# A change to a kernel

A Trainium2 kernel in raw Bass. Each change is traced through the code before it is run; then its result is given, and at the end why.

## The inputs

From the reference program:

~~~python
D_MODEL = 1024
BATCH = 1
SEQ = 512
DEPTH = 2
D_MIX = D_MODEL
SSD_HEADS = 8
SSD_HEAD_DIM = 64
SSD_WIDTH = SSD_HEADS * SSD_HEAD_DIM
SSD_GROUPS = 2
SSD_STATE = 128
SSD_CONV = 4
SSD_CHUNK = 128
SSD_CONV_DIM = SSD_WIDTH + 2 * SSD_GROUPS * SSD_STATE
MLA_HEADS = 4
MLA_Q_LORA = 256
MLA_KV_LORA = 128
MLA_NOPE = 64
MLA_ROPE = 32
MLA_V = 64
MLA_QK = MLA_NOPE + MLA_ROPE
MLA_WIDTH = MLA_HEADS * MLA_V
ROPE_BASE = 10000.0
MOBA_HEADS = 4
MOBA_HEAD_DIM = 64
MOBA_WIDTH = MOBA_HEADS * MOBA_HEAD_DIM
MOBA_BLOCK = 256
MOBA_TOPK = 3
Q_BLOCK = 128
REL_BUCKETS = 32
REL_MAX_DIST = 128
N_EXPERTS = 16
N_EXPERT_GROUPS = 4
EXPERTS_PER_GROUP = N_EXPERTS // N_EXPERT_GROUPS
TOPK_GROUPS = 1
TOPK_EXPERTS = 2
D_EXPERT = 512
EPS = 1e-6
IN_SIZES = (SSD_WIDTH, SSD_CONV_DIM, SSD_HEADS, MLA_Q_LORA, MLA_KV_LORA, MLA_ROPE, MOBA_WIDTH, MOBA_WIDTH, MOBA_WIDTH)
N_IN = sum(IN_SIZES)
kernel_name = "hybrid_ssd_mla_moba_moe_block"
~~~

The reference program's inputs, by name, type and shape:

~~~text
x: float32 [1, 512, 1024]
c: float32 [1, 1024]
ada_w: float32 [2, 1024, 6144]
ada_b: float32 [2, 6144]
norm_mix_g: float32 [2, 1024]
norm_ffn_g: float32 [2, 1024]
w_in: float32 [2, 1024, 2728]
ssd_conv_w: float32 [2, 4, 1024]
ssd_conv_b: float32 [2, 1024]
ssd_dt_bias: float32 [2, 8]
ssd_a_log: float32 [2, 8]
ssd_d: float32 [2, 8]
ssd_norm_g: float32 [2, 512]
mla_q_norm_g: float32 [2, 256]
mla_w_uq: float32 [2, 256, 384]
mla_kv_norm_g: float32 [2, 128]
mla_w_ukv: float32 [2, 128, 512]
mla_q_gain: float32 [2, 96]
mla_k_gain: float32 [2, 96]
mla_out_g: float32 [2, 256]
moba_q_gain: float32 [2, 64]
moba_k_gain: float32 [2, 64]
moba_out_g: float32 [2, 256]
rel_bias: float32 [32, 4]
w_out: float32 [2, 1024, 1024]
router_w: float32 [1024, 16]
router_bias: float32 [16]
moe_w_gate: float32 [2, 16, 1024, 512]
moe_w_up: float32 [2, 16, 1024, 512]
moe_w_down: float32 [2, 16, 512, 1024]
~~~

## The kernel

This version passes the check below. Parts that the changes do not touch are left out, as marked.

~~~python
from contextlib import ExitStack
import numpy as np
import concourse.bass as bass
from concourse import mybir
F32 = mybir.dt.float32
F32R = mybir.dt.float32r
I32 = mybir.dt.int32
ACT = mybir.ActivationFunctionType
ALU = mybir.AluOpType
AX = mybir.AxisListType
P = 128
S, D, DEPTH = 512, 1024, 2
T = S // P
KD = D // P
NH, HP, NST = 8, 64, 128
NIN = 2728
MH, DQ, DN, DR, DV = 4, 96, 64, 32, 64
NE, DE = 16, 512
NOV = 7
NTL = NE + 1
NT = 24
# ... lines 22 to 25 left out
C_ID, C_TRI, C_NEG, C_STR, C_ONE, C_MASK = 0, 128, 256, 384, 512, 640
# ... lines 27 to 31 left out
C_N = C_HALF + 1
# ... lines 33 to 42 left out
    half = DR // 2
# ... lines 44 to 71 left out
        self.eng, self.sem, self.n = eng, sem, 0
# ... lines 73 to 76 left out
def trunk(nc, A, out, cpack, bucket_oh, relv, hf_rows, y_rows, mod_rows):
# ... lines 78 to 83 left out
    def sem(name):
        sems.append(ctx.enter_context(nc.semaphore(name)))
        return sems[-1]
    x = sb("x", [P, T, D])
    mod = sb("mod", [P, 6 * D])
    gain = sb("gain", [P, D])
    actT = sb("actT", [P, KD, S])
    cst = sb("cst", [P, C_N])
# ... lines 92 to 94 left out
    csil = sb("csil", [P, KD])
    prow = sb("prow", [64, P])
    pcol = sb("pcol", [P, 64])
    hpar = sb("hpar", [P, 3, NH])
    sml = sb("sml", [P, 1024])
    slot_idx = sb("slot_idx", [P, NT], I32)
    pos_i = sb("pos_i", [P, 2, T], I32)
    ctl = sb("ctl", [1, 1 + NOV], I32)
    turn_mark = sb("turn_mark", [1, 1], I32)
    ring = sb("ring", [P, 3, 4096])
    work = sb("work", [P, 20480])
# ... lines 106 to 109 left out
    def view(off, *dims, of=work):
        n = int(np.prod(dims))
        v = of[:, off:off + n]
        if len(dims) == 2:
            return v.rearrange("p (a b) -> p a b", a=dims[0])
        if len(dims) == 3:
            return v.rearrange("p (a b c) -> p a b c", a=dims[0], b=dims[1])
        return v
    proj = view(0, T, NPROJ)
    XB = 516
    xbcT = view(6816, 8, XB)
# ... lines 121 to 138 left out
    rtmp = ring[:, 2, 0:1280].rearrange("p (a b) -> p a b", a=4)
    sq = ring[:, 2, 1280:2816]
    sq_moba = view(18432, 1024)
    zeros = view(19968, 512)
# ... lines 143 to 149 stand in the diff
    def ada_rows(j):
        return biasm[:, j, :] if j < 2 else ada_late_rows
    def ada_row_of(m):
        return ada_rows(m // 4)[32 * (m % 4):32 * (m % 4) + 1, :]
    def h_row(base, t):
        return hfrow[:, t, :] if base else hrow[:, t % 2, :]
# ... lines 156 to 158 left out
    slots = [ring[:, n, :] for n in range(3)] + [view(4096 * n, 4096) for n in range(3)]
    xg = view(12288, 2, D)
    xeT = view(14336, KD, P)
# ... lines 162 to 168 stand in the diff
    hT3 = view(18432 + 384, P)
    xeT_r = view(14336, KD, P, of=work_r)
# ... lines 171 to 176 left out
    down_hi_last = [(0, 2, mod_r[:, 2048:4096]), (2, 3, mod_r[:, 4096:5120])]
    def down_high(e):
# ... lines 179 to 185 stand in the diff
        _, a0, _, buf = next(h for h in hi_parts if h[0] == j and h[1] <= k < h[2])
        return buf[:, 512 * (k - a0):512 * (k - a0) + 512]
    def sv(off, n):
        return sml[:, off:off + n]
    ss_x, rs_x = sv(0, 4), sv(4, 4)
# ... lines 191 to 209 left out
    w12 = route[:, 896:904].rearrange("p (a t) -> p a t", a=2)
# ... lines 211 to 223 left out
    ps = [ctx.enter_context(nc.psum_tensor(f"ps{n}", [P, 512], F32)) for n in range(8)]
# ... lines 225 to 229 left out
    stri = cst[:, C_STR:C_STR + P]
    ones = cst[:, C_ONE:C_ONE + P]
    epsc = cst[:, C_EPS:C_EPS + 1]
# ... lines 233 to 239 stand in the diff
    ada_late_ld = [sem(f"ada_late_piece{j}_loaded") for j in range(2)]
    ada_b_ld = sem("ada_bias_rows_loaded")
    ada_late_b_ld = sem("ada_late_bias_rows_loaded")
    ada_sm = sem("ada_products_added")
# ... lines 244 to 246 left out
    modb_ld = sem("mod_bias_loaded")
    bias_ld = sem("attention_bias_loaded")
    zero_wr = sem("further_rows_zeroed")
    slot_ld = [sem(f"slot{n}_loaded") for n in range(6)]
    vch = sem("vector_step")
    ach = sem("scalar_step")
    gch = sem("gpsimd_step")
    acc_ps = sem("acc_in_psum")
    win_ev = sem("w_in_block_out")
    wo_ev = sem("w_out_block_out")
    pcol_ps = sem("params_transposed")
    pcol_sb = sem("params_in_columns")
    xss = sem("x_squares_summed")
    g_used = sem("gain_used")
    hrow_dn = sem("h_row_done")
    h_ps = sem("h_transposed")
    h_ev = sem("h_columns_out")
    pads = sem("conv_pads_zeroed")
    hl_dn = sem("h_columns_low_done")
# ... lines 266 to 298 left out
    xrs = sem("x_rstd_done")
# ... lines 300 to 350 left out
    y_ps = sem("expert_out_in_psum")
# ... lines 352 to 366 left out
    cg = [sem(f"choices_gathered{n}") for n in range(T)]
# ... lines 368 to 434 stand in the diff
            a.activation(csil[:], ps[5][:, 0:KD], ACT.Silu).then_inc(ach, 1)
            for h in range(MH):
                a.wait_ge(acc_ps, h + 2)
                a.activation(bias_rows[:, h, 0:512], ps[h][:, :], ACT.Copy).then_inc(ach, 1)
# ... lines 439 to 448 stand in the diff
    def ada_added(m, half):
        return ada_sm, ADA_ADDS * m + (KD // 2) * (half + 1)
    def ada_piece(m, half):
# ... lines 452 to 458 stand in the diff
        return (layer, 4 + m) if m < NEARLY else ((layer + 1) % DEPTH, m - NEARLY)
    in_width = [min(512, NIN - 512 * b) for b in range(6)]
    groups = [("in", b, t) for b in IN_ORDER for t in range(T)] + [("out", b, t) for t in range(T) for b in range(2)]
# ... lines 462 to 465 left out
    def in_part(b, half):
        n, wd, i = RING["in", b], in_width[b], IN_ORDER.index(b)
        cols = slice(4 * wd * half, 4 * wd * (half + 1))
        return slots[n][:, cols], slots_r[n][:, cols], in_hi[2 * (i % 2) + half][:, 0:4 * wd]
    def out_part(b, half):
# ... lines 471 to 485 stand in the diff
        def at_layer(ap, names="a n"):
            return ap[bass.ds(L, 1)]
        with nc.Block() as block:
            def load_in(engine, i):
                b, w = IN_ORDER[i], in_width[IN_ORDER[i]]
                src = A["w_in"][bass.ds(L, 1), :, 512 * b:512 * b + w].rearrange("l (k p) n -> p (l k) n", p=P)
                engine.dma_start(slots[RING["in", b]][:, 0:KD * w].rearrange("p (k n) -> p k n", k=KD), src
                                 ).then_inc(slot_ld[RING["in", b]], 16)
            @block.sync
            def _(sp):
                def load_out(b):
                    sp.wait_ge(*read_by_pe("in", IN_ORDER[4 + b]))
                    src = A["w_out"][bass.ds(L, 1), :, 512 * b:512 * b + 512].rearrange("l (k p) n -> p (l k) n", p=P)
# ... lines 499 to 512 left out
                def load_ada_bias(j, loaded):
                    layer, b = ada_block(4 * j, L)
                    src = A["ada_b"][bass.ds(layer, 1), 512 * b:512 * b + 2048].rearrange("l (r n) -> (l r) n", r=4)
                    sp.dma_start(ada_rows(j)[0:P:32, :], src).then_inc(loaded, 16)
                sp.wait_ge(pads, 1)
                rows = [(A["ssd_conv_w"][bass.ds(L, 1)].rearrange("l k (f p) -> (l k f) p", p=P), 0, 32, P),
                        (A["ssd_conv_b"][bass.ds(L, 1)].rearrange("l (f p) -> (l f) p", p=P), 32, 8, P),
                        (A["mla_q_norm_g"][bass.ds(L, 1)].rearrange("l (f p) -> (l f) p", p=P), 40, 2, P),
                        (A["mla_kv_norm_g"][bass.ds(L, 1)].rearrange("l (f p) -> (l f) p", p=P), 42, 1, P),
                        (A["ssd_norm_g"][bass.ds(L, 1)].rearrange("l (f p) -> (l f) p", p=P), 43, 4, P),
                        (A["mla_out_g"][bass.ds(L, 1)].rearrange("l (f p) -> (l f) p", p=P), 47, 2, P),
# ... lines 524 to 541 stand in the diff
                            sp.wait_ge(*ada_added((piece - 3) // 2, (piece - 3) % 2))
                        load_ada(m, half)
                sp.wait_ge(*ada_added(NEARLY - 1, 1))
                load_mla()
                load_out(0)
                sp.wait_ge(acc_ps, w_in_read)
                sp.wait_ge(row_st[0], 16)
                sp.wait_ge(row_st[1], 16)
                src = bass.AP(tensor=relv.tensor, offset=relv.offset + P - 1,
                              ap=[[MH * 640 - 1, P], [640, MH], [1, S]])
                sp.dma_start(biasm[:], src).then_inc(bias_ld, 16)
                sp.dma_start(mod[:, 2 * D:], mod_rows[bass.ds(L, 1), 2 * D:].broadcast_to([P, 4 * D])).then_inc(modb_ld, 16)
# ... lines 554 to 585 left out
                for e in range(2, NTL):
# ... lines 587 to 594 left out
                    if e >= 3:
                        sp.wait_ge(y_ps, 2 * (e - 3) + 2)
                        load_expert(3 * ((e - 1) % 2) + 2, 2, e - 1)
                sp.wait_ge(y_ps, 2 * (NTL - 3) + 2)
# ... lines 599 to 605 stand in the diff
                        sp.wait_ge(turn, i + 1)
                        eid = sp.value_load(ctl[0:1, bass.ds(i + 2, 1)], min_val=0, max_val=NE - 1)
                        for j, (w, k) in enumerate(((w_gate, KD), (w_up, KD), (w_down, 4))):
# ... lines 609 to 615 stand in the diff
                    if n >= 2:
                        kind = groups[n - 2][0]
                        pe.wait_ge({"in": win_ev, "out": wo_ev}[kind], out_before(n - 1, kind))
                def ada_total(m, bank):
# ... lines 620 to 622 left out
                    pe.matmul(bank[:, :], ones, ada_acc[m % 2], start=True, stop=True).then_inc(ada_ps, 1)
                def to_columns(t):
                    pe.wait_ge(hrow_dn, t + 1)
                    if t >= 2:
                        pe.wait_ge(hl_dn, 2 * (t - 1))
                    for j in range(2):
                        for k in range(4):
                            tr = pe.transpose(h_bank(0, t, j)[:, P * k:P * k + P],
                                              h_row(0, t)[:, P * (4 * j + k):P * (4 * j + k) + P], ident)
                        tr.then_inc(h_ps, 1)
# ... lines 633 to 641 left out
                def router(t):
                    pe.wait_ge(h_ev, 2 * (T + t + 1))
                    for k in range(KD):
                        mm = pe.matmul(ps[4][0:NE, P * t:P * t + P], rw[:, k, :], actT[:, k, P * t:P * t + P],
                                       start=k == 0, stop=k == KD - 1)
                    mm.then_inc(rt_ps, 1)
                def router_rows(t):
                    pe.wait_ge(rt_ex, t + 1)
                    pe.transpose(ps[5][:, NE * t:NE * t + NE], rt_cols, cst[0:NE, C_ID:C_ID + NE]).then_inc(rt_rows, 1)
# ... lines 651 to 670 stand in the diff
                                first_, last_ = k == 0 and m == 0, k == KD - 1 and m == 2
                                if b in (1, 2):
                                    mm = pe.matmul(ps[n % 2][:, :], w_[:, P * t:P * t + P], h_, start=first_, stop=last_)
# ... lines 674 to 679 stand in the diff
                pe.wait_ge(dta_dn, 1)
                pe.matmul(ps[2][:, 0:32], tri, dta, start=True, stop=True)
                pe.matmul(ps[2][:, 32:64], ones, dta, start=True, stop=True).then_inc(cum_ps, 1)
# ... lines 683 to 934 left out
                with pe.Fori(0, NOV - 1) as i:
                    with pe.If(nov > i + 1):
# ... lines 937 to 948 left out
                        mm.then_inc(ov_gu, 1)
# ... lines 950 to 955 left out
                        for b in range(2):
                            for k in range(4):
                                mm = pe.matmul(ps[6 + b][:, :], hT[:, k, :], w[:, k, 512 * b:512 * b + 512],
                                               start=k == 0, stop=k == 3)
                        mm.then_inc(ov_yp, 1)
            @block.scalar
# ... lines 962 to 977 stand in the diff
                def columns_out(base, t):
                    for j in range(2):
                        n = 2 * (base + t) + j
                        a.wait_ge(h_ps, n + 1)
# ... lines 982 to 1000 stand in the diff
                    p0 = 32 * (m % 4)
                    a.activation(ada_row_of(m), bank[p0:p0 + 1, :], ACT.Copy).then_inc(ada_row, 1)
                def dt_exp():
                    a.wait_ge(sp_u, 1)
                    a.activation(ex, au, ACT.Exp, scale=-1.0).then_inc(sp_e, 1)
                    a.wait_ge(par, 14 * 16)
                    a.activation(ealog, hpar[:, 1, :], ACT.Exp).then_inc(sp_e, 1)
                def latent_squares():
                    a.wait_ge(win_ev, 12)
                    a.wait_ge(silu_dn, 8)
                    for t in range(T):
                        if t:
                            a.wait_ge(c_ss, 2 * t)
                        a.activation(yt_sq[:, 0:256], proj[:, t, CQ0:CQ0 + 256], ACT.Square, accum_out=ss_c[:, t:t + 1]
# ... lines 1015 to 1042 stand in the diff
                            latent_squares()
                        if n == 18:
# ... lines 1045 to 1047 left out
                a.activation(cums, ps[2][:, 0:64], ACT.Copy).then_inc(cum_sb, 1)
# ... lines 1049 to 1214 left out
            def _(v):
# ... lines 1216 to 1219 left out
                def ada_add(m, k):
                    acc = ada_acc[m % 2]
                    if k == KD:
                        if m == 0:
                            v.wait_ge(ada_b_ld, 32)
                        if m == NEARLY:
                            v.wait_ge(ada_late_b_ld, 16)
                        row = slice(32 * (m % 4), 32 * (m % 4) + 1)
                        v.tensor_tensor(acc[row, :], acc[row, :], ada_row_of(m), ALU.add).then_inc(ada_sm, 1)
                        add.n += 1
                        return
                    buf, loaded, count = ada_piece(m, k // 4)
                    if k % 4 == 0:
                        v.wait_ge(loaded, count)
                    w = buf[:, 512 * (k % 4):512 * (k % 4) + 512]
                    if k:
                        add(v.scalar_tensor_tensor(acc, w, csil[:, k:k + 1], acc, ALU.mult, ALU.add))
                    else:
                        if m >= 2:
                            v.wait_ge(ada_ps, m - 1)
                        add(v.tensor_scalar(acc, w, csil[:, 0:1], None, ALU.mult))
                def ada_sum(m):
                    for k in range(KD + 1):
                        ada_add(m, k)
                v.memset(prow[:], 0.0).then_inc(pads, 1)
                def w_out_add(t, b):
# ... lines 1246 to 1252 left out
                    v.tensor_tensor(x_, x_, ws[:, n % 2, :], ALU.add).then_inc(wo_ev, 1)
                def h_low(t):
                    for j in range(2):
                        v.wait_ge(h_ev, 2 * t + j + 1)
                        v.tensor_tensor(hL[:, 4 * j:4 * j + 4, P * t:P * t + P],
                                        h_bank(0, t, j)[:, :].rearrange("p (k n) -> p k n", k=4),
                                        actT_r[:, 4 * j:4 * j + 4, P * t:P * t + P].bitcast(F32), ALU.subtract
                                        ).then_inc(hl_dn, 1)
                def in_weights_lo(i):
                    for half in range(2):
                        raw, lo, hi = in_part(IN_ORDER[i], half)
                        v.wait_ge(in_w_hi, 2 * i + half + 1)
# ... lines 1265 to 1285 stand in the diff
                    w_out_add(0, 0)
                    w_out_add(0, 1)
                    by_k = "p (q k) -> p k q"
                    for t in range(T):
                        if t < T - 1:
                            w_out_add(t + 1, 0)
                        v.wait_ge(wo_ev, 2 * t + 2)
                        if t:
                            v.wait_ge(hrow_dn, T + 2 * t)
                        step(v.tensor_tensor(h_scaled, x[:, t, :], g_, ALU.mult))
                        v.wait_ge(xrs, t + 2)
                        for j in range(2):
                            half = slice(4 * j, 4 * j + 4)
                            v.scalar_tensor_tensor(h_row(T, t).rearrange("p (k q) -> p k q", k=KD)[:, half, :],
                                                   h_scaled.rearrange(by_k, k=KD)[:, half, :], rs_x[:, t:t + 1],
                                                   mod[:, 3 * D:4 * D].rearrange(by_k, k=KD)[:, half, :],
# ... lines 1302 to 1316 stand in the diff
                    step(v.tensor_scalar(y_, xbcT[:, f, 3:3 + S], pcol[:, 24 + f:25 + f], pcol[:, 32 + f:33 + f],
                                         ALU.mult, ALU.add))
                    for k in (2, 1, 0):
                        ins = v.scalar_tensor_tensor(y_, xbcT[:, f, k:k + S], pcol[:, 8 * k + f:8 * k + f + 1], y_,
                                                     ALU.mult, ALU.add)
                        if k:
# ... lines 1323 to 1344 stand in the diff
                step(v.tensor_tensor(u3, proj[:, :, DT0:DT0 + NH], bc(hpar[:, 0:1, :], T, NH), ALU.add))
                v.scalar_tensor_tensor(au, u, -1.0, u, ALU.mult, ALU.max).then_inc(sp_u, 1)
                ada_sum(5)
# ... lines 1348 to 1663 left out
                v.wait_ge(y_ev, 2 * NTL)
                v.wait_ge(pos_dn, 2)
                nov = v.value_load(ctl[0:1, 0:1], min_val=0, max_val=NOV)
                with v.Fori(0, NOV - 1) as i:
                    with v.If(nov > i + 1):
                        v.wait_ge(ov_si, i + 1)
                        v.tensor_tensor(hid, ps[1][:, :], sg, ALU.mult).then_inc(ov_hd, 1)
# ... lines 1671 to 1682 stand in the diff
                def rstd(dst, src, width, done):
# ... lines 1684 to 1691 stand in the diff
                    dst = mod_rows[bass.ds(layer, 1), 512 * b:512 * b + 2048].rearrange("l (r n) -> (l r) n", r=4)
                    g.dma_start(dst, ada_rows(j)[0:P:32, :]).then_inc(row_st[j], 16)
# ... lines 1694 to 1792 left out
                g.wait_ge(yw[0], 16 * (NTL // 2 + 1))
                g.wait_ge(yw[1], 16 * (NTL // 2))
                g.wait_ge(pos_dn, 2)
                g.wait_ge(xt_ev, 2 * NTL)
                g.memset(turn_mark[:], 0).then_inc(turn, 1)
                nov = g.value_load(ctl[0:1, 0:1], min_val=0, max_val=NOV)
                for i in range(1, NOV):
                    with g.If(nov > i):
                        gather(xg[:, 1, :], slot_idx[:, NE + i:NE + i + 1], ov_g)
                        g.wait_ge(ov_ye, i)
# ... lines 1803 to 1822 stand in the diff
        "mla_k_gain", "mla_out_g", "moba_q_gain", "moba_k_gain", "moba_out_g", "rel_bias", "w_out", "router_w",
        "router_bias", "moe_w_gate", "moe_w_up", "moe_w_down"]
def kernel(**inputs):
# ... lines 1826 to 1833 left out
    cpack, bucket_oh = shape_constants()
# ... lines 1835 to 1838 left out
    relv = nc.dram_tensor("bias_by_distance", (P, MH, 640), F32, kind="Internal").ap()
    hf_rows = nc.dram_tensor("ffn_rows", (S, D), F32, kind="Internal").ap()
    y_rows = nc.dram_tensor("expert_rows", (P * NT, D), F32, kind="Internal").ap()
    mod_rows = nc.dram_tensor("modulation_rows", (DEPTH + 1, 6 * D), F32, kind="Internal").ap()
# ... lines 1843 to 1845 left out
~~~

## The check

Each version is built for the chip and then run in the instruction-level simulator with its race detector on. The run must end, and the outputs must be finite and agree with the reference within bounds. A version can fail by a data race, a semaphore race, a deadlock, NaN or inf, wrong values, a read of memory that it has not written, or a refusal by the build. The simulator fills memory that was never written with NaN and refuses most reads of bytes that still belong to an earlier tile.

## Change 1, to the kernel above

~~~diff
--- before.py
+++ after.py
@@ -143,7 +143,8 @@
     hrow = view(18432, 2, D)
     hfrow = view(12288, T, D)
     h_scaled = gain[:]
-    ada_bufs = [ring[:, 0, 0:2048], ring[:, 0, 2048:4096], view(18432, 2048)]
+    ada_bufs = [ring[:, 2, 0:2048], ring[:, 2, 2048:4096], view(18432, 2048)]
+    ada_late_bufs = [ring[:, 0, 0:2048], ring[:, 0, 2048:4096]]
     ada_acc = [gain[:, 512 * j:512 * j + 512] for j in range(2)]
     ada_late_rows = view(19968, 512)
     yt_sq = view(s0 + 6144, 512)
@@ -162,7 +163,9 @@
     sg = view(15360, 512)
     hid = view(15872, 512)
     ysb = view(16384, 2, D)
-    chosen = view(4096, 2 * T, D)
+    chosen = view(0, 2 * T, D)
+    square = view(17408, D)
+    x_scaled = gain[:]
     hT_r = view(18432, 3, P, of=work_r)
     hT_lo = view(19968, 3, P, of=work_r)
     hT = view(18432, 4, P)
@@ -179,7 +182,7 @@
         return down_hi_last if e == NTL - 1 else down_hi_parts
     hL = mod_r[:, 2048:6144].rearrange("p (k n) -> p k n", k=KD)
     in_hi = [view(s0 + 2048 * n, 2048, of=work_r) for n in range(3)] + [mod_r[:, 0:2048]]
-    IN_ORDER = (1, 2, 3, 0, 4, 5)
+    IN_ORDER = (3, 1, 2, 0, 4, 5)
     yL = view(6816, KD, S, of=work_r)
     out_hi = [mod_r[:, 0:2048]] + [view(n, 2048, of=work_r) for n in (17600, 0, 2048)]
     def hi_chunk(j, k):
@@ -233,7 +236,9 @@
     par = sem("small_params_loaded")
     gain_ld = sem("gain_loaded")
     next_ld = [sem(f"next_ada_block{b}_loaded") for b in range(4)]
-    next_b = sem("next_ada_bias_loaded")
+    next_b = sem("next_shift_scale_loaded")
+    next_in = sem("next_input_weights_loaded")
+    xg_dn = sem("x_scaled")
     next_ps = sem("next_ada_in_psum")
     next_ev = sem("next_ada_block_out")
     ada_ld = [sem(f"ada_piece{j}_loaded") for j in range(3)]
@@ -368,67 +373,98 @@
     cdn = sem("token_tile_combined")
     first, last = sems[0].num, sems[-1].num
     assert last - first == len(sems) - 1
-    ADA_AT_START = (0, 1, 2, 0)
+    ADA_AT_START = (3, 4, 5, 2)
     FURTHER = (4, 5, 2)
-    def first_ada(sp, layer, where, b0, b1):
-        for b in range(b0, b1):
-            if b == 3:
-                sp.wait_ge(next_ps, 1)
-            src = A["ada_w"][bass.ds(layer, 1), :, 512 * b:512 * b + 512].rearrange("l (k p) n -> p (l k) n", p=P)
-            sp.dma_start(slots[where[b]].rearrange("p (k n) -> p k n", k=KD), src).then_inc(next_ld[b], 16)
-    def first_ada_bias(sp, layer):
-        sp.dma_start(mod[:, 0:2 * D], A["ada_b"][bass.ds(layer, 1), 0:2 * D].broadcast_to([P, 2 * D])).then_inc(next_b, 16)
-    def first_ada_sums(pe, where, banks):
-        for b, bank in enumerate(banks):
-            pe.wait_ge(next_ld[b], 16)
-            w = slots[where[b]].rearrange("p (k n) -> p k n", k=KD)
-            for k in range(KD):
-                mm = pe.matmul(ps[bank][:, :], csil[:, k:k + 1].to_broadcast([P, P]), w[:, k, :],
-                               start=k == 0, stop=k == KD - 1)
-            mm.then_inc(next_ps, 1)
-    def first_ada_out(v, banks):
-        v.wait_ge(next_b, 16)
-        for b, bank in enumerate(banks):
-            v.wait_ge(next_ps, b + 1)
-            m_ = mod[:, 512 * b:512 * b + 512]
-            v.tensor_tensor(m_, ps[bank][:, :], m_, ALU.add).then_inc(next_ev, 1)
-    bias_rows = view(1024, MH, 640)
+    def first_ada(sp, b):
+        src = A["ada_w"][0:1, :, 512 * b:512 * b + 512].rearrange("l (k p) n -> p (l k) n", p=P)
+        sp.dma_start(slots[ADA_AT_START[b]].rearrange("p (k n) -> p k n", k=KD), src).then_inc(next_ld[b], 16)
+    def load_first_in(sp, layer, i):
+        b, w = IN_ORDER[i], min(512, NIN - 512 * IN_ORDER[i])
+        src = A["w_in"][bass.ds(layer, 1), :, 512 * b:512 * b + w].rearrange("l (k p) n -> p (l k) n", p=P)
+        sp.dma_start(slots[1 - i % 2][:, 0:KD * w].rearrange("p (k n) -> p k n", k=KD), src).then_inc(next_in, 16)
+    def load_mix_gain(sp, layer):
+        sp.dma_start(gain[:], A["norm_mix_g"][bass.ds(layer, 1)].broadcast_to([P, D])).then_inc(next_in, 16)
+    start_acc = [view(16384 + 512 * j, 512) for j in range(2)]
+    one_hot = work[0:33, 12288:12932]
+    bias_rows = view(13312, MH, 640)
     with nc.Block() as block:
         @block.sync
         def _(sp):
             sp.dma_start(cst[:], cpack).then_inc(par, 16)
-            sp.dma_start(work[0:33, 0:644], bucket_oh).then_inc(par, 16)
+            sp.dma_start(one_hot, bucket_oh).then_inc(slot_ld[2], 16)
+            sp.dma_start(prow[0:KD, :], A["c"].rearrange("a (k p) -> (a k) p", p=P)).then_inc(modb_ld, 16)
+            first_ada(sp, 0)
+            first_ada(sp, 1)
             sp.dma_start(sml[0:32, 0:4], A["rel_bias"]).then_inc(gain_ld, 16)
-            sp.dma_start(prow[0:KD, :], A["c"].rearrange("a (k p) -> (a k) p", p=P)).then_inc(modb_ld, 16)
-            first_ada(sp, 0, ADA_AT_START, 0, 3)
-            first_ada_bias(sp, 0)
+            sp.dma_start(mod[:, 0:2 * D], A["ada_b"][0:1, 0:2 * D].broadcast_to([P, 2 * D])).then_inc(next_b, 16)
+            first_ada(sp, 2)
             sp.dma_start(x[:], A["x"].rearrange("a (t p) d -> p (a t) d", p=P)).then_inc(slot_ld[0], 16)
+            first_ada(sp, 3)
+            load_mix_gain(sp, 0)
+            load_first_in(sp, 0, 0)
+            load_first_in(sp, 0, 1)
             sp.dma_start(rw[:], A["router_w"].rearrange("(p k) e -> p k e", p=P)).then_inc(slot_ld[0], 16)
             sp.dma_start(rbias[:], A["router_bias"].rearrange("(a e) -> a e", a=1).broadcast_to([P, NE])
                          ).then_inc(slot_ld[0], 16)
             sp.wait_ge(ach, 6)
             sp.dma_start(relv, bias_rows).then_inc(slot_ld[1], 16)
-            first_ada(sp, 0, ADA_AT_START, 3, 4)
             sp.wait_ge(slot_ld[1], 16)
             sp.wait_ge(slot_ld[0], 48)
+            sp.wait_ge(next_in, 48)
         @block.tensor
         def _(pe):
-            pe.wait_ge(par, 32)
+            def first_ada_block(b, bank):
+                pe.wait_ge(next_ld[b], 16)
+                w = slots[ADA_AT_START[b]].rearrange("p (k n) -> p k n", k=KD)
+                for k in range(KD):
+                    mm = pe.matmul(ps[bank][:, :], csil[:, k:k + 1].to_broadcast([P, P]), w[:, k, :],
+                                   start=k == 0, stop=k == KD - 1)
+                mm.then_inc(next_ps, 1)
+            def first_ada_total(j, bank):
+                pe.wait_ge(ada_sm, KD * (j + 1))
+                pe.matmul(ps[bank][:, :], ones, start_acc[j], start=True, stop=True).then_inc(next_ps, 1)
+            pe.wait_ge(par, 16)
             pe.wait_ge(modb_ld, 16)
             pe.transpose(ps[5][:, 0:KD], prow[0:KD, :], cst[0:KD, C_ID:C_ID + KD]).then_inc(acc_ps, 1)
+            pe.wait_ge(ach, 1)
+            first_ada_block(0, 6)
             pe.wait_ge(gain_ld, 16)
             pe.wait_ge(vch, 1)
             for h in range(MH):
                 w = sml[0:33, h:h + 1].to_broadcast([33, P])
-                pe.matmul(ps[h][:, :], w, work[0:33, 0:512], start=True, stop=True)
-                pe.matmul(ps[4][:, P * h:P * h + P], w, work[0:33, 512:640], start=True, stop=True).then_inc(acc_ps, 1)
+                pe.matmul(ps[h][:, :], w, one_hot[:, 0:512], start=True, stop=True)
+                pe.matmul(ps[4][:, P * h:P * h + P], w, one_hot[:, 512:640], start=True, stop=True).then_inc(acc_ps, 1)
+            first_ada_total(0, 7)
+            first_ada_block(2, 5)
             pe.wait_ge(ach, 3)
-            first_ada_sums(pe, ADA_AT_START, (6, 7, 0, 1))
+            first_ada_total(1, 0)
         @block.vector
         def _(v):
-            v.wait_ge(par, 32)
-            v.tensor_copy(sml[32:33, 0:4], work[32:33, 640:644]).then_inc(vch, 1)
-            first_ada_out(v, (6, 7, 0, 1))
+            def first_ada_sum(j, b):
+                acc, w = start_acc[j], slots[ADA_AT_START[b]].rearrange("p (k n) -> p k n", k=KD)
+                v.wait_ge(next_ld[b], 16)
+                for k in range(KD):
+                    if k:
+                        v.wait_ge(ada_sm, KD * j + k)
+                        ins = v.scalar_tensor_tensor(acc, w[:, k, :], csil[:, k:k + 1], acc, ALU.mult, ALU.add)
+                    else:
+                        ins = v.tensor_scalar(acc, w[:, 0, :], csil[:, 0:1], None, ALU.mult)
+                    ins.then_inc(ada_sm, 1)
+            def first_ada_out(n, b, bank):
+                v.wait_ge(next_ps, n + 1)
+                m_ = mod[:, 512 * b:512 * b + 512]
+                v.tensor_tensor(m_, ps[bank][:, :], m_, ALU.add).then_inc(next_ev, 1)
+            v.wait_ge(slot_ld[2], 16)
+            v.wait_ge(gain_ld, 16)
+            v.tensor_copy(sml[32:33, 0:4], work[32:33, 12928:12932]).then_inc(vch, 1)
+            v.wait_ge(ach, 1)
+            first_ada_sum(0, 1)
+            v.wait_ge(next_b, 16)
+            first_ada_out(0, 0, 6)
+            first_ada_out(1, 1, 7)
+            first_ada_sum(1, 3)
+            first_ada_out(2, 2, 5)
+            first_ada_out(3, 3, 0)
         @block.scalar
         def _(a):
             a.wait_ge(acc_ps, 1)
@@ -439,10 +475,10 @@
             a.activation(bias_rows[:, :, 512:640], ps[4][:, :].rearrange("p (h n) -> p h n", h=MH), ACT.Copy
                          ).then_inc(ach, 1)
     nc.all_engine_barrier(sems_to_clear=range(first, last + 1))
-    RING = {("in", b): 1 + i % 2 for i, b in enumerate(IN_ORDER)}
-    RING.update({("mla", 0): 0, ("out", 0): 1, ("out", 1): 2})
+    RING = {("in", b): 1 - i % 2 for i, b in enumerate(IN_ORDER)}
+    RING.update({("mla", 0): 2, ("out", 0): 1, ("out", 1): 2})
     NADA, NEARLY = 12, 8
-    ADA_AFTER = {4: 0, 8: 1, 12: 2, 13: 3, 14: 4, 16: 5, 18: 6, 20: 7}
+    ADA_AFTER = {6: 0, 10: 1, 14: 2, 16: 3, 18: 4, 20: 5, 22: 6, 23: 7}
     ADA_LATE = {14: 8, 22: 9, 30: 10}
     ADA_ADDS = KD + 1
     HEADS = [4, 5, 6, 7, 0, 1, 2, 3]
@@ -452,7 +488,7 @@
         piece = 2 * m + half
         if m < NEARLY:
             return ada_bufs[piece % 3], ada_ld[piece % 3], 16 * (piece // 3 + 1)
-        return ada_bufs[half], ada_late_ld[half], 16 * (m - NEARLY + 1)
+        return ada_late_bufs[half], ada_late_ld[half], 16 * (m - NEARLY + 1)
     def ada_total_ready(m):
         return ada_sm, ADA_ADDS * (m + 1)
     def ada_block(m, layer):
@@ -471,15 +507,15 @@
         n, cols = RING["out", b], slice(2048 * half, 2048 * (half + 1))
         return slots[n][:, cols], slots_r[n][:, cols], out_hi[2 * b + half]
     def out_loaded(b):
-        return slot_ld[RING["out", b]], 16 * (len(IN_ORDER) // 2 + 1)
+        return slot_ld[RING["out", b]], 48
     def in_loaded(b):
-        return slot_ld[RING["in", b]], 16 * (IN_ORDER.index(b) // 2 + 1)
+        return slot_ld[RING["in", b]], 16 * (IN_ORDER.index(b) // 2)
     def out_before(n, kind):
         return sum(1 for g in groups[:n] if g[0] == kind)
     DQK = [DQ] * MH + [HP] * MH
     o_col = [CQ0 + DV * h for h in range(MH)] + [MQ0 + HP * h for h in range(MH)]
     y_col = [0, 128, 256, 384, CQ0, CQ0 + 128, MQ0, MQ0 + 128]
-    base_ld = [32 + 16, 64 + 16, 64 + 16]
+    base_ld = [32 + 16, 48 + 16, 48 + 16]
     def expert_loaded(e, odd, j):
         return slot_ld[3 * odd + j], 8 * (e + 1) if odd else 8 * e + base_ld[j]
     with nc.Fori(0, DEPTH) as L:
@@ -524,18 +560,17 @@
                         (A["moba_out_g"][bass.ds(L, 1)].rearrange("l (f p) -> (l f) p", p=P), 49, 2, P),
                         (A["mla_q_gain"][bass.ds(L, 1)], 51, 1, DQ), (A["mla_k_gain"][bass.ds(L, 1)], 52, 1, DQ),
                         (A["moba_q_gain"][bass.ds(L, 1)], 53, 1, HP), (A["moba_k_gain"][bass.ds(L, 1)], 54, 1, HP)]
-                sp.dma_start(gain[:], A["norm_mix_g"][bass.ds(L, 1)].broadcast_to([P, D])).then_inc(gain_ld, 16)
-                load_in(sp, 0)
                 for src, r0, nr, w in rows:
                     sp.dma_start(prow[r0:r0 + nr, 0:w], src).then_inc(par, 16)
                 for n, name in enumerate(("ssd_dt_bias", "ssd_a_log", "ssd_d")):
                     sp.dma_start(hpar[:, n, :], A[name][bass.ds(L, 1)].broadcast_to([P, NH])).then_inc(par, 16)
-                load_in(sp, 1)
                 load_ada_bias(0, ada_b_ld)
                 load_ada_bias(1, ada_b_ld)
                 for m in range(NEARLY):
                     for half in range(2):
                         piece = 2 * m + half
+                        if piece == 0:
+                            sp.wait_ge(hrow_dn, 3)
                         if piece == 2:
                             sp.wait_ge(h_ps, 2 * T)
                         if piece >= 3:
@@ -599,7 +634,15 @@
                 load_expert(2, 2, number)
                 sp.wait_ge(gu_ps, 2 * NTL)
                 sp.wait_ge(row_st[2], 16)
-                sp.dma_start(mod[:, 0:2 * D], mod_rows[bass.ds(L + 1, 1), 0:2 * D].broadcast_to([P, 2 * D])).then_inc(next_b, 16)
+                with sp.If(L < DEPTH - 1):
+                    sp.dma_start(mod[:, 0:2 * D], mod_rows[bass.ds(L + 1, 1), 0:2 * D].broadcast_to([P, 2 * D])
+                                 ).then_inc(next_b, 16)
+                    load_first_in(sp, (L + 1) % DEPTH, 0)
+                    load_first_in(sp, (L + 1) % DEPTH, 1)
+                    sp.wait_ge(y_ps, 2 * (NTL - 1))
+                    load_mix_gain(sp, (L + 1) % DEPTH)
+                    sp.wait_ge(next_b, 16)
+                    sp.wait_ge(next_in, 48)
                 nov = sp.value_load(ctl[0:1, 0:1], min_val=0, max_val=NOV)
                 with sp.Fori(0, NOV - 1) as i:
                     with sp.If(nov > i + 1):
@@ -609,7 +652,6 @@
                             sp.dma_start(slots[FURTHER[j]].rearrange("p (k n) -> p k n", k=k),
                                          w[bass.ds(L * NE + eid, 1)].rearrange("o p k n -> p (o k) n")
                                          ).then_inc(ov_w, 16)
-                sp.wait_ge(next_b, 16)
             @block.tensor
             def _(pe):
                 def bank_free(n):
@@ -651,20 +693,20 @@
                 def keep_warm(count):
                     for _ in range(count):
                         pe.matmul(ps[7][:, 0:P], ident, ident, start=True, stop=True)
-                for t in range(T):
-                    to_columns(t)
-                pe.wait_ge(hl_dn, 2 * T)
-                pe.wait_ge(par, 14 * 16)
-                pe.transpose(ps[2][:, 0:64], prow[:], cst[0:64, C_ID:C_ID + 64]).then_inc(pcol_ps, 1)
+                to_columns(0)
                 for i, b in enumerate(IN_ORDER):
                     wd = in_width[b]
                     w_parts = [in_part(b, half) for half in range(2)]
                     for t in range(T):
                         n = group_no[("in", b, t)]
                         bank_free(n)
+                        if i == 0:
+                            pe.wait_ge(hl_dn, 2 * t + 2)
                         for k in range(KD):
                             if t == 0 and k % 4 == 0:
                                 pe.wait_ge(in_w_lo, 2 * i + k // 4 + 1)
+                            if i == 0 and k == 4 and t < T - 1:
+                                to_columns(t + 1)
                             _, lo, hi = (ap.rearrange("p (k n) -> p k n", k=4)[:, k % 4, :] for ap in w_parts[k // 4])
                             hh, hl = actT_r[:, k, :], hL[:, k, :]
                             for m, (w_, h_) in enumerate(((hi, hl), (lo, hh), (hi, hh))):
@@ -674,6 +716,10 @@
                                 else:
                                     mm = pe.matmul(ps[n % 2][:, 0:wd], h_[:, P * t:P * t + P], w_, start=first_, stop=last_)
                         mm.then_inc(acc_ps, 1)
+                        if n == T:
+                            pe.wait_ge(hl_dn, 2 * T)
+                            pe.wait_ge(par, 14 * 16)
+                            pe.transpose(ps[2][:, 0:64], prow[:], cst[0:64, C_ID:C_ID + 64]).then_inc(pcol_ps, 1)
                         if n in ADA_AFTER:
                             ada_total(ADA_AFTER[n], ps[6 + ADA_AFTER[n] % 2])
                 pe.wait_ge(pcol_sb, 1)
@@ -962,16 +1008,18 @@
             def _(a):
                 step = Counted(a, ach)
                 def x_squares(t, after_w_out):
-                    if after_w_out:
-                        a.wait_ge(wo_ev, 2 * t + 2)
+                    a.wait_ge(*((wo_ev, 2 * t + 2) if after_w_out else (cdn, t + 1)))
                     if t:
                         a.wait_ge(xss, t + (T if after_w_out else 0))
-                    unused = view(4096, D) if after_w_out else hrow[:, 1, :]
-                    a.activation(unused, x[:, t, :], ACT.Square, accum_out=ss_x[:, t:t + 1]).then_inc(xss, 1)
+                    a.activation(view(4096, D) if after_w_out else square, x[:, t, :], ACT.Square,
+                                 accum_out=ss_x[:, t:t + 1]).then_inc(xss, 1)
                 def in_weights_hi(i):
-                    a.wait_ge(*in_loaded(IN_ORDER[i]))
+                    if i >= 2:
+                        a.wait_ge(*in_loaded(IN_ORDER[i]))
                     for half in range(2):
                         raw, _, hi = in_part(IN_ORDER[i], half)
+                        if i == 1 and half == 0:
+                            a.wait_ge(hrow_dn, 2)
                         if i == 1 and half == 1:
                             a.wait_ge(hrow_dn, T)
                         a.activation(hi, raw, ACT.Copy).then_inc(in_w_hi, 1)
@@ -982,19 +1030,22 @@
                         a.activation((actT if base else actT_r)[:, 4 * j:4 * j + 4, P * t:P * t + P],
                                      h_bank(base, t, j)[:, :].rearrange("p (k n) -> p k n", k=4), ACT.Copy
                                      ).then_inc(h_ev, 1)
+                def row_block_out(n, i, t):
+                    c0 = 512 * IN_ORDER[i] - 1024
+                    a.wait_ge(acc_ps, n + 1)
+                    a.activation(proj[:, t, c0:c0 + in_width[IN_ORDER[i]]], ps[n % 2][:, 0:in_width[IN_ORDER[i]]],
+                                 ACT.Copy).then_inc(win_ev, 1)
+                in_weights_hi(0)
                 for t in range(T):
+                    if t == T - 1:
+                        row_block_out(0, 0, 0)
                     x_squares(t, False)
-                for t in range(T):
-                    if t == 2:
-                        in_weights_hi(0)
                     columns_out(0, t)
-                a.wait_ge(pcol_ps, 1)
-                a.activation(pcol[:], ps[2][:, 0:64], ACT.Copy).then_inc(pcol_sb, 1)
                 in_weights_hi(1)
-                a.wait_ge(pads, 2)
                 a.wait_ge(ach, step.n)
                 def conv_silu(f):
                     a.wait_ge(conv_dn, f + 1)
+                    a.wait_ge(pads, 2)
                     a.activation(xbcT[:, f, 3:3 + S], yt[:, f % 2, :], ACT.Silu).then_inc(silu_dn, 1)
                 def ada_row_out(m, bank):
                     a.wait_ge(ada_ps, m + 1)
@@ -1015,28 +1066,26 @@
                                      ).then_inc(c_ss, 1)
                         a.activation(yt_sq[:, 256:384], proj[:, t, CKV0:CKV0 + 128], ACT.Square,
                                      accum_out=ss_c[:, 4 + t:5 + t]).then_inc(c_ss, 1)
-                m = 0
                 for i, b in enumerate(IN_ORDER):
                     for t in range(T):
                         n = group_no[("in", b, t)]
                         a.wait_ge(acc_ps, n + 1)
                         if b in (1, 2):
-                            dst = xbcT[:, 4 * (b - 1) + t, 3:3 + S]
+                            a.activation(xbcT[:, 4 * (b - 1) + t, 3:3 + S], ps[n % 2][:, :], ACT.Copy).then_inc(win_ev, 1)
                         elif b == 0:
-                            dst = proj[:, t, 0:512]
-                        else:
-                            c0 = 512 * b - 1024
-                            dst = proj[:, t, c0:c0 + in_width[b]]
-                        a.activation(dst, ps[n % 2][:, 0:in_width[b]], ACT.Silu if b == 0 else ACT.Copy
-                                     ).then_inc(win_ev, 1)
+                            a.activation(proj[:, t, 0:512], ps[n % 2][:, :], ACT.Silu).then_inc(win_ev, 1)
+                        elif n:
+                            row_block_out(n, i, t)
                         if t == T - 1 and i + 2 < len(IN_ORDER):
                             load_in(a, i + 2)
-                        if 1 <= m <= 8:
-                            conv_silu(m - 1)
-                        m += 1
+                        if n == T:
+                            a.wait_ge(pcol_ps, 1)
+                            a.activation(pcol[:], ps[2][:, 0:64], ACT.Copy).then_inc(pcol_sb, 1)
+                        if 6 <= n <= 13:
+                            conv_silu(n - 6)
                         if n in ADA_AFTER:
                             ada_row_out(ADA_AFTER[n], ps[6 + ADA_AFTER[n] % 2])
-                        if t == 0 and 1 <= i < len(IN_ORDER) - 1:
+                        if t == 1 and 1 <= i < len(IN_ORDER) - 1:
                             in_weights_hi(i + 1)
                         if n == 15:
                             dt_exp()
@@ -1265,21 +1314,49 @@
                         v.tensor_tensor(lo, raw, hi.bitcast(F32), ALU.subtract).then_inc(in_w_lo, 1)
                 def h_gain(n, scale):
                     g_ = mod[:, D * scale:D * scale + D]
-                    v.wait_ge(gain_ld, 16 * n)
+                    v.wait_ge(gain_ld, 16 * (n - 1))
                     v.scalar_tensor_tensor(g_, g_, 1.0, gain[:], ALU.add, ALU.mult).then_inc(g_used, 1)
                     v.wait_ge(g_used, n)
                     return g_
-                def mixer_rows():
-                    g_ = h_gain(1, 1)
-                    v.wait_ge(xrs, 1)
+                def mixer_rows(combine):
+                    g_ = mod[:, D:2 * D]
+                    v.scalar_tensor_tensor(g_, g_, 1.0, gain[:], ALU.add, ALU.mult).then_inc(g_used, 1)
+                    in_weights_lo(0)
+                    def chosen_added(t, j):
+                        if combine:
+                            if j == 0:
+                                v.wait_ge(cg[t], 32)
+                            else:
+                                v.wait_ge(vch, step.n)
+                            ins = v.scalar_tensor_tensor(x[:, t, :], chosen[:, 2 * t + j, :], w12[:, j, t:t + 1],
+                                                         x[:, t, :], ALU.mult, ALU.add)
+                        elif j:
+                            ins = v.memset(turn_mark[:], 0)
+                        else:
+                            return
+                        if j:
+                            ins.then_inc(cdn, 1)
+                        else:
+                            step(ins)
+                    chosen_added(0, 0)
+                    chosen_added(0, 1)
+                    v.wait_ge(g_used, 1)
                     for t in range(T):
-                        h_ = h_row(0, t)
+                        v.wait_ge(cdn, t + 1)
+                        if t:
+                            v.wait_ge(hrow_dn, t)
+                        v.tensor_tensor(x_scaled, x[:, t, :], g_, ALU.mult).then_inc(xg_dn, 1)
+                        if t < T - 1:
+                            chosen_added(t + 1, 0)
+                        v.wait_ge(xrs, t + 1)
+                        v.wait_ge(xg_dn, t + 1)
                         if t >= 2:
                             v.wait_ge(h_ps, 2 * (t - 1))
-                        step(v.scalar_tensor_tensor(h_, x[:, t, :], rs_x[:, t:t + 1], g_, ALU.mult, ALU.mult))
-                        v.tensor_tensor(h_, h_, mod[:, 0:D], ALU.add).then_inc(hrow_dn, 1)
-                        if t:
-                            h_low(t - 1)
+                        v.scalar_tensor_tensor(h_row(0, t), x_scaled, rs_x[:, t:t + 1], mod[:, 0:D], ALU.mult, ALU.add
+                                               ).then_inc(hrow_dn, 1)
+                        if t < T - 1:
+                            chosen_added(t + 1, 1)
+                        h_low(t)
                 def ffn_rows():
                     v.wait_ge(modb_ld, 16)
                     g_ = h_gain(2, 4)
@@ -1302,15 +1379,20 @@
                                                    ALU.mult, ALU.add).then_inc(hrow_dn, 1)
                         if t < T - 1:
                             w_out_add(t + 1, 1)
-                mixer_rows()
-                h_low(T - 1)
-                in_weights_lo(0)
+                vch0, ada0 = step.n, 0
+                with v.If(L > 0):
+                    mixer_rows(True)
+                vch1 = step.n
+                with v.If(L < 1):
+                    mixer_rows(False)
+                    v.memset(turn_mark[:], 0).then_inc(vch, vch1 - vch0)
+                    v.wait_ge(vch, vch1)
                 in_weights_lo(1)
                 v.wait_ge(pcol_sb, 1)
                 v.memset(xbcT[:, :, 0:3], 0.0).then_inc(pads, 1)
                 v.wait_ge(pads, 2)
                 def conv(f):
-                    v.wait_ge(win_ev, f + 1)
+                    v.wait_ge(win_ev, T + f + 1)
                     if f >= 2:
                         v.wait_ge(silu_dn, f - 1)
                     y_ = yt[:, f % 2, :]
@@ -1323,22 +1405,25 @@
                             step(ins)
                         else:
                             ins.then_inc(conv_dn, 1)
+                ada_sum(0)
                 conv(0)
                 conv(1)
-                ada_sum(0)
+                in_weights_lo(2)
                 conv(2)
                 conv(3)
+                ada_sum(1)
                 conv(4)
-                in_weights_lo(2)
-                ada_sum(1)
                 conv(5)
+                in_weights_lo(3)
                 conv(6)
                 conv(7)
-                in_weights_lo(3)
                 ada_sum(2)
-                ada_sum(3)
+                for k in range(5):
+                    ada_add(3, k)
+                in_weights_lo(4)
+                for k in range(5, ADA_ADDS):
+                    ada_add(3, k)
                 ada_sum(4)
-                in_weights_lo(4)
                 v.wait_ge(par, 14 * 16)
                 v.wait_ge(win_ev, 12)
                 u3 = u.rearrange("p (t h) -> p t h", t=T)
@@ -1671,12 +1756,6 @@
                         v.wait_ge(ov_yp, i + 1)
                         v.tensor_tensor(ysb[:, 0, 0:512], ps[6][:, :], gf[:, 0:512], ALU.mult)
                         v.tensor_tensor(ysb[:, 0, 512:1024], ps[7][:, :], gf[:, 512:1024], ALU.mult).then_inc(ov_ye, 1)
-                for t in range(T):
-                    v.wait_ge(cg[t], 32)
-                    step(v.scalar_tensor_tensor(x[:, t, :], chosen[:, 2 * t, :], w12[:, 0, t:t + 1], x[:, t, :],
-                                                ALU.mult, ALU.add))
-                    v.scalar_tensor_tensor(x[:, t, :], chosen[:, 2 * t + 1, :], w12[:, 1, t:t + 1], x[:, t, :],
-                                           ALU.mult, ALU.add).then_inc(cdn, 1)
             @block.gpsimd
             def _(g):
                 step = Counted(g, gch)
@@ -1684,8 +1763,17 @@
                     step(g.tensor_scalar(dst, src, 1.0 / width, EPS, ALU.mult, ALU.add))
                     g.tensor_tensor(dst, dst, cst[:, C_HALF:C_HALF + 1].to_broadcast(list(dst.shape)), ALU.pow
                                     ).then_inc(done, 1)
-                g.wait_ge(xss, T)
-                rstd(rs_x, ss_x, D, xrs)
+                def gather_chosen(t, j):
+                    g.indirect_dma_start(out=chosen[:, 2 * t + j, :], out_offset=None, in_=y_rows,
+                                         in_offset=bass.IndirectOffsetOnAxis(ap=pos_i[:, j, t:t + 1], axis=0)
+                                         ).then_inc(cg[t], 16)
+                with g.If(L > 0):
+                    for t in range(T):
+                        for j in range(2):
+                            gather_chosen(t, j)
+                for t in range(T):
+                    g.wait_ge(xss, t + 1)
+                    rstd(rs_x[:, t:t + 1], ss_x[:, t:t + 1], D, xrs)
                 def store_ada_rows(j):
                     layer, b = (L, 4 + 4 * j) if j < 2 else (L + 1, 0)
                     g.wait_ge(ada_row, 4 * (j + 1))
@@ -1803,20 +1891,33 @@
                         g.dma_start(yv[NE + i], ysb[:, 0, :]).then_inc(ov_yw, 16)
                         g.wait_ge(ov_yw, 16 * i)
                         g.memset(turn_mark[:], 0).then_inc(turn, 1)
-                for t in range(T):
-                    for j in range(2):
-                        g.indirect_dma_start(out=chosen[:, 2 * t + j, :], out_offset=None, in_=y_rows,
-                                             in_offset=bass.IndirectOffsetOnAxis(ap=pos_i[:, j, t:t + 1], axis=0)
-                                             ).then_inc(cg[t], 16)
-                for t in range(T):
-                    g.wait_ge(cg[t], 32)
                 g.dma_reset(range(first, last + 1))
         nc.all_engine_barrier(sems_to_clear=range(first, last + 1))
     with nc.Block() as block:
+        @block.gpsimd
+        def _(g):
+            for t in range(T):
+                for j in range(2):
+                    g.indirect_dma_start(out=chosen[:, 2 * t + j, :], out_offset=None, in_=y_rows,
+                                         in_offset=bass.IndirectOffsetOnAxis(ap=pos_i[:, j, t:t + 1], axis=0)
+                                         ).then_inc(cg[t], 16)
+            for t in range(T):
+                g.wait_ge(cg[t], 32)
+        @block.vector
+        def _(v):
+            for t in range(T):
+                v.wait_ge(cg[t], 32)
+                v.scalar_tensor_tensor(x[:, t, :], chosen[:, 2 * t, :], w12[:, 0, t:t + 1], x[:, t, :], ALU.mult, ALU.add
+                                       ).then_inc(vch, 1)
+                v.wait_ge(vch, t + 1)
+                v.scalar_tensor_tensor(x[:, t, :], chosen[:, 2 * t + 1, :], w12[:, 1, t:t + 1], x[:, t, :],
+                                       ALU.mult, ALU.add).then_inc(cdn, 1)
         @block.sync
         def _(sp):
-            sp.dma_start(out.rearrange("a (t p) d -> p (a t) d", p=P), x[:]).then_inc(par, 16)
-            sp.wait_ge(par, 16)
+            for t in range(T):
+                sp.wait_ge(cdn, t + 1)
+                sp.dma_start(out[0, P * t:P * t + P, :], x[:, t, :]).then_inc(par, 16)
+            sp.wait_ge(par, 16 * T)
     ctx.close()
 _INS = ["x", "c", "ada_w", "ada_b", "norm_mix_g", "norm_ffn_g", "w_in", "ssd_conv_w", "ssd_conv_b", "ssd_dt_bias",
         "ssd_a_log", "ssd_d", "ssd_norm_g", "mla_q_norm_g", "mla_w_uq", "mla_kv_norm_g", "mla_w_ukv", "mla_q_gain",
~~~

### Trace

1. The diff in order.
- `ada_bufs[0:2]` move to ring 2; `ada_late_bufs` stay in ring 0. `chosen` becomes work 0..8191, `square` work 17408..18431, and `x_scaled` is `gain`.
- `IN_ORDER` is (3,1,2,0,4,5). New semaphores are `next_in` and `xg_dn`.
- Startup: one-hot rows, modulation sums partly on Vector, first two w_in blocks and the mix gain loaded early.
- `RING` is 1 - i%2, `("mla",0)` goes to slot 2, and `in_loaded`, `out_loaded` and `base_ld` are recounted.
- Sync: piece 0 waits `hrow_dn`; loads for the next layer sit under `If`.
- Tensor: transposes interleave with block 3, and the pcol transpose follows group 4.
- Scalar: squares per tile after `cdn`, `row_block_out`, and shifted conv SiLUs.
- Vector: `mixer_rows(combine)`, two `If` arms, conv counts plus T, ada order.
- Gpsimd: gathers at the layer's start; rstd per tile on `xrs`. A final block combines and stores.

2. Startup sums. `first_ada_sum(0,1)` increments `ada_sm` to 8 and the PE total waits 8. Sum 1 reaches 16, and its total waits `KD*2` = 16. PE increments `next_ps` in the order block 0, total 0, block 2, total 1, and Vector waits 1, 2, 3, 4. Bank 5 is reused from the `csil` transpose: Scalar reads it before `ach` 1, and PE waited for `ach` 1. Bank 0 is reused after `ach` 3, the wait the old code also placed before its banks 0 and 1; with `ach` 1 for csil, 2 is head 0's copy. This closes.

3. Startup memory. `one_hot` is columns 12288..12931 and its bias entry is read at 12928..12931, inside it. Block 0 sits in slot 3 (0..4095), block 1 in slot 4 (4096..8191), block 2 in slot 5 (8192..12287) and block 3 in ring slot 2. `bias_rows` is 13312..15871 and `start_acc` 16384..17407. They are disjoint. `load_first_in` fills slots 1 and 0, away from slot 2.

4. Load counts. i=0 and i=1 are preloaded and `in_weights_hi` skips their wait; the `next_in` 48 wait plus the startup barrier, or plus the layer barrier, covers them. i=2 goes to slot 1 with value 16, i=4 to slot 1 with 32, out 0 to slot 1 with 48. Slot 0 gets i=3 at 16 and i=5 at 32, so `base_ld[0]` = 48 fits 32+16. Slot 1's 48+16 fits too. Slot 2 holds the MLA weights and out 1; the MLA loader is left out, but its old base of 32 in slot 0 agrees with 32+16 = 48 there.

5. Does interleaving deadlock PE, Scalar and Vector? PE does `to_columns(0)`, then group 0 waits `hl_dn` 2. Vector runs `in_weights_lo(0)` first, then row 0, then `h_low(0)`, fed by Scalar `columns_out(0,0)`. At k=4 PE does `to_columns(1)`, needing `hrow_dn` 2, which Vector reaches after `h_low(0)`. Group 1 holds `to_columns(2)`. Group 2 asks `bank_free(2)`: `win_ev` 1. Scalar issues `row_block_out(0,0,0)` at t=3 before `columns_out(0,3)`, and it needs only `acc_ps` 1. Group 2 then runs `to_columns(3)`. There is no cycle.

6. Does `row_block_out(0)` overwrite an unread `chosen`? It writes proj tile 0 columns 512..1023, inside `chosen[0]`. The matmul group 0 required `hl_dn` 2, after the combine of tile 0. Tile 3 of this block lies at about 5624..6135, in `chosen[5]`, already combined by then. The xbcT area from 6816 receives groups 4 onward, after tile 3's `hl_dn`. This closes.

7. The two arms. In the True arm, `step` is used once per tile, four times, so `vch1 - vch0` = 4. The False arm calls no step, and its memset adds 4. `cdn` reaches 4 in either arm. `g_used` is 1 in either, and `h_gain(2,4)` waits `g_used` 2 and `gain_ld` 16*(2-1) = 16, right because the mix gain no longer counts there. Values agree.

8. `xrs` next. Before: `g.wait_ge(xss, T)` then a single `rstd(rs_x, ss_x, D, xrs)`, so the mixer contributed 1, and `mixer_rows` waited `xrs` 1. Now `for t in range(T): ... rstd(rs_x[:, t:t + 1], ..., xrs)` contributes 4. The mixer waits `t + 1`: 1, 2, 3, 4, right.

9. Who else waits on `xrs`? `ffn_rows` holds `v.wait_ge(xrs, t + 2)` just before `scalar_tensor_tensor` reads `rs_x[:, t:t + 1]`. That line lies between the hunks and is unchanged. Its values are 2, 3, 4, 5. With the old base of 1 these named the four ffn rstds. With the new base of 4 they should be reached at 5, 6, 7, 8.

10. By hand. t=0: value 2 was reached in the mixer phase, so the wait is already met. t=1 and t=2: 3 and 4 likewise. t=3: 5 is met by ffn tile 0's rstd, not tile 3's. The Gpsimd ffn lines are left out, but `x_squares(t, True)` recomputes `ss_x` with xss offset T, and the old numbering 1 + (t+1) shows one increment per tile.

11. Does anything else order the read? Vector's waits before it in `ffn_rows` are `modb_ld`, `gain_ld`, its own `g_used`, `acc_ps`, `wo_ev` up to 2t+2, its own `hrow_dn` and its own `vch` work. `wo_ev` precedes Scalar's squares, which precede the Gpsimd rstd; it orders those engines behind Vector, not Vector behind them. The gain multiply is Vector's own. So Vector reads `rs_x[:, 0:1]` while Gpsimd's multiply-add and `pow` write the same bytes, unordered. The Trainium skill's overview says that engines run in parallel and synchronize only through semaphores.

12. Is it a semaphore race instead? All printed `xrs` increments come from Gpsimd rstd calls, in sequence, and the value 2 is unambiguously the mixer's second. The threshold is simply too low, which leaves the memory accesses unordered. Stale mixer values would also give wrong FFN rows, but the detector meets the unordered pair in layer 0.

13. The remaining places. Under `If(L < DEPTH-1)` sync loads rings 1 and 0 after `gu_ps` 2*NTL, and `gain` after `y_ps` 2*(NTL-1). The full use of `gain` there is in left-out lines. The final block's tile stores wait `cdn` t+1, each from Vector's second add. Nothing precedes the `rs_x` fault.

14. Weighing: the startup, ring counts, `chosen` overlay and interleaving hold. The unchanged `xrs, t + 2` against a base raised from 1 to 4 fails on every schedule. The forecast is a data race on `rs_x` in the first layer's FFN normalization.

Verdict before the run: it fails with a data race (chance of passing: 4 in 100).

### Result

The version failed with a data race.

~~~text
RaceCondition: Single-core race (core 0)
READ(sml) without proper synchronization with prior op WRITE(sml) which is Pool instruction #90, but this READ is only synchronized with Pool instructions through #87.
Prior Instruction I-6809 :  PL TensorTensor wait:S[gpsimd_step]>=51 out=[dt.float32@sml_set+4:[[1024, 128], [1, 1]]] in=[dt.float32@sml_set+4:[[1024, 128], [1, 1]], dt.float32@cst_set+1489:[[1490, 128], [1, 1]]] op=AluOpType.pow  update:S[x_rstd_done]++1
Current Instruction I-5957 : DVE TensorScalarPtr wait:S[x_rstd_done]>=2 out=[dt.float32@work_set+12288:[[20480, 128], [1, 512]]] in=[dt.float32@gain_set:[[1024, 128], [1, 4], [8, 128]], dt.float32@sml_set+4:[[1024, 128], [1, 1]], dt.float32@mod_set+3072:[[6144, 128], [1, 4], [8, 128]]] op0=AluOpType.mult reverse0=False op1=AluOpType.add reverse1=False apply_transpose=False is_tensor_scalar_addr=False is_scalar_tensor_tensor=True is_tensor_tensor_scan=False negate_second_output=False  update:S[h_row_done]++1
~~~

## Trying a fix

Steps 9 to 11 found this fault. The message's `S[x_rstd_done]>=2` is `ffn_rows`' `v.wait_ge(xrs, t + 2)` at t=0; its read of `sml` column 4 is covered through Pool #87, while the FFN `pow` writing it is #90.

~~~diff
--- before.py
+++ after.py
@@ -1371,5 +1371,5 @@
                             v.wait_ge(hrow_dn, T + 2 * t)
                         step(v.tensor_tensor(h_scaled, x[:, t, :], g_, ALU.mult))
-                        v.wait_ge(xrs, t + 2)
+                        v.wait_ge(xrs, T + t + 1)
                         for j in range(2):
                             half = slice(4 * j, 4 * j + 4)
~~~

The mixer leaves `xrs` at 4, so `T + t + 1` waits for 5, 6, 7 and 8, one FFN rstd per tile. The message shows a single-column `pow` that raises `xrs` by 1, which supports that count. No deadlock follows if the left-out Pool loop makes one increment per tile. The remaining risk is a second fault behind the first: the next-layer loads into `gain` and ring slots, the `chosen` overlay, or the two arms' counts. Chance of passing: 77 in 100.

The patched version passed the check.

The run confirms that waits for 5 to 8 can all be met and leave no race or wrong value in the simulator; the patched version was not run on a chip. The patch cures the fault: each FFN tile waits for its own rstd and no later one, and no part of the change is given up. One increment per tile in the left-out Gpsimd lines was a guess that the trace and forecast made, and the pass agrees with it.

## Why change 1 failed

A threshold on a counting semaphore must include every increment since its last clear that comes before the wanted one. The rule comes from the code, and the message confirms it. Before the change the mixer raised `xrs` once, so `t + 2` named the FFN's own rstd.

A chip could be harmed too: with engines ordered only by semaphores, Vector can take the mixer's scale or a half-made value.

The trace in hindsight. The forecast before the first run was right, by the real cause. Steps 8 to 11 decided it. Step 10's "5 is met by ffn tile 0's rstd" recounts correctly, since 4 + 1 = 5.

Step 14's "fails on every schedule" holds for the missing order, which is what the detector reports; whether a chip reads a stale value depends on timing.

The first result settles the doubt about the left-out Gpsimd lines of the FFN as far as tile 0: a `pow` on column 0 alone raises `x_rstd_done`. The patched version keeps the ring counts, overlays and interleaving of steps 4 to 7, which bears them out in the simulator. Step 4's MLA loader and step 13's `gain` use rested on left-out lines.

To carry over. When a change alters how many times a semaphore is raised, as where one increment becomes one per tile, recount every later wait on that semaphore, including waits that stand unchanged between the hunks.
